# A change to a kernel

A Trainium2 kernel in raw Bass. Each change is traced through the code before it is run; then its result is given, and at the end why.

## The inputs

From the reference program:

~~~python
D_MODEL = 1024
BATCH = 1
SEQ = 1024
DEPTH = 2
N_MEM = 256
EPS = 1e-6
CHUNK = 64
CONV_W = 4
GLA_HEADS = 4
GLA_DK = 64
GLA_DV = 128
GLA_KEY = GLA_HEADS * GLA_DK
GLA_VAL = GLA_HEADS * GLA_DV
GLA_GATE_RANK = 16
GLA_GATE_NORM = 16.0
LRU_WIDTH = D_MODEL // 2
LRU_BLOCKS = 4
LRU_BLOCK = LRU_WIDTH // LRU_BLOCKS
LRU_C = 8.0
AB_IN = 2 * GLA_KEY + 2 * GLA_VAL + GLA_GATE_RANK + 2 * LRU_WIDTH
AB_MIX = GLA_VAL + LRU_WIDTH
GDN_HEADS = 8
GDN_DK = 128
GDN_DV = 128
GDN_KEY = GDN_HEADS * GDN_DK
GDN_VAL = GDN_HEADS * GDN_DV
GDN_CONV_CH = 2 * GDN_KEY + GDN_VAL
GDN_IN = GDN_CONV_CH + GDN_VAL + 2 * GDN_HEADS
XA_HEADS = 4
XA_DH = D_MODEL // XA_HEADS
D_FF = 4 * D_MODEL
N_EVEN = (DEPTH + 1) // 2
N_ODD = DEPTH // 2
kernel_name = "hybrid_gla_rglru_gdn_memxattn_block"
F32 = jnp.float32
~~~

The reference program's inputs, by name, type and shape:

~~~text
x: float32 [1, 1024, 1024]
mem: float32 [1, 256, 1024]
mix_pre_g: float32 [2, 1024]
mix_post_g: float32 [2, 1024]
ab_w_in: float32 [1, 1024, 2576]
gla_gk_w2: float32 [1, 16, 256]
gla_gk_b: float32 [1, 256]
gla_norm_g: float32 [1, 128]
lru_conv_w: float32 [1, 4, 512]
lru_conv_b: float32 [1, 512]
lru_w_a: float32 [1, 4, 128, 128]
lru_b_a: float32 [1, 512]
lru_w_x: float32 [1, 4, 128, 128]
lru_b_x: float32 [1, 512]
lru_lambda: float32 [1, 512]
ab_w_out: float32 [1, 1024, 1024]
gdn_w_in: float32 [1, 1024, 4112]
gdn_conv_w: float32 [1, 4, 3072]
gdn_a_log: float32 [1, 8]
gdn_dt_bias: float32 [1, 8]
gdn_norm_g: float32 [1, 128]
gdn_w_out: float32 [1, 1024, 1024]
xa_pre_g: float32 [2, 1024]
xa_mem_g: float32 [2, 1024]
xa_post_g: float32 [2, 1024]
xa_w_q: float32 [2, 1024, 1024]
xa_w_kv: float32 [2, 1024, 2048]
xa_w_o: float32 [2, 1024, 1024]
mlp_pre_g: float32 [2, 1024]
mlp_post_g: float32 [2, 1024]
mlp_w1: float32 [2, 1024, 4096]
mlp_w2: float32 [2, 4096, 1024]
~~~

## The kernel

This version passes the check below. Parts that the changes do not touch are left out, as marked.

~~~python
from contextlib import ExitStack
import concourse.bass as bass
from concourse import mybir
F32 = mybir.dt.float32
F32R = mybir.dt.float32r
U8 = mybir.dt.uint8
ALU = mybir.AluOpType
ACT = mybir.ActivationFunctionType
AX_X = mybir.AxisListType.X
ds = bass.ds
P = 128
D = 1024
SEQ = 1024
KT = D // P
HALF = 512
N_MEM = 256
CH = 128
# ... lines 18 to 24 left out
GDN_H = 8
XA_H = 4
XA_T = 2
MLP_G, MLP_T = 8, 4
CREDIT = 2
# ... lines 30 to 38 left out
        self.sem, self.names, self.next = sem, names.split(), 0
    def credit(self, eng):
        self.eng = eng
        eng.sem_inc(self.sem, self.AHEAD * len(self.names))
    def at(self, name, i=0):
        return (i + self.AHEAD) * len(self.names) + (self.names.index(name) + 1)
# ... lines 45 to 52 left out
        self.eng, self.sem, self.base, self.k = eng, sem, 0, 0
# ... lines 54 to 57 left out
    def loop(self, n, per, body):
        base, self.k = self.base + self.k, 0
        with self.eng.Fori(0, n) as i:
            self.base = i * per + base if per else base
            body(i)
            assert self.k == per, (self.k, per)
        self.base, self.k = base + n * per, 0
def schedule():
    plan, after = {}, []
    unit = 0
    def stage(name, blocks, extra=0):
        nonlocal unit
        plan[name] = (len(after), unit)
# ... lines 71 to 76 left out
    for layer in range(2):
# ... lines 78 to 89 left out
def build(nc, xT, memT, wstream, lru_w, gk_w2, pvec_in, consts_in, masks_in, outT):
    plan, after = schedule()
    NB = len(after)
    U_MLP = 3 * MLP_T
    base = (nc.sbuf_base + 63) // 64 * 64
    with ExitStack() as ctx:
        def place(name, kib, shape, dt):
            return nc.alloc_sbuf_tensor_at(name, shape, dt, offset=base + int(kib * 1024))
        def sem(name):
            return ctx.enter_context(nc.semaphore(name))
        hres = place("hres", 0, [P, KT, SEQ], F32)
        lin = place("lin", 0, [P, KT * SEQ], F32)
        act = place("act", 32, [P, KT, 2, SEQ], F32R)
        wraw = place("wraw", 96, [P, 2, D], F32)
        whl = place("whl", 104, [P, 2, 2, D], F32R)
# ... lines 105 to 108 left out
        work = place("work", 126, [P, 20, SEQ], F32)
        hid = place("hid", 126 + 8 * 4, [P, MLP_T, 2, SEQ], F32R)
        memhl = place("memhl", 126 + 12 * 4, [P, 2, KT * N_MEM], F32R)
        ps = ctx.enter_context(nc.psum_tensor("ps", [P, 8, HALF], F32))
# ... lines 113 to 118 left out
        def unit(t, n=1):
            return flat(work[:, t:t + n, :])
# ... lines 121 to 124 left out
        def tile(buf, t):
            return flat(buf[:, ds(t, 1), :])
        def part(t, hl):
            return act[:, ds(t, 1), hl, :].rearrange("p a n -> p (a n)")
        def bank(b, n=1):
            return flat(ps[:, b:b + n, :])
        def slot(u):
            return bank(2 * (u % 2), 2)
        def col(name, k=0):
            return pvec[:, ds(k + COL[name], 1)]
        def over(ap, n):
            return ap.unsqueeze(2).to_broadcast([P, ap.shape[1], n])
        def every(ap, n):
            return ap.unsqueeze(1).to_broadcast([P, n, ap.shape[1]])
# ... lines 139 to 144 stand in the diff
        const_in, x_in, m_in, lruw_in = sem("const_in"), sem("x_in"), sem("m_in"), sem("lruw_in")
        cols_set = sem("cols_set")
        act_chain, dve_chain = sem("act_chain"), sem("dve_chain")
        act_waits, dve_waits = sem("act_waits"), sem("dve_waits")
        sq_done, sq_used = sem("sq_done"), sem("sq_used")
        stat_done, rstd_ready = sem("stat_done"), sem("rstd_ready")
        xn_ready = sem("xn_ready")
        hi_ready, act_ready = sem("hi_ready"), sem("act_ready")
        h_new = sem("h_new")
        mem_sq, mem_ssq, mem_stat, mem_rstd = sem("mem_sq"), sem("mem_ssq"), sem("mem_stat"), sem("mem_rstd")
        mem_n, mem_hi, mem_ready = sem("mem_n"), sem("mem_hi"), sem("mem_ready")
        vt_done, v_ready = sem("vt_done"), sem("v_ready")
        head_ready = sem("head_ready")
# ... lines 158 to 165 stand in the diff
        gk_log, gk_part, gk_cum = sem("gk_log"), sem("gk_part"), sem("gk_cum")
        gprep = Steps(sem("gla_prep"), "sub")
        gpool = Steps(sem("gla_pool"), "E")
        gsel = Steps(sem("gla_select"), "m0 L0 m1 L1 m2 L2 m3 L3 S")
        gexp = Steps(sem("gla_exp"), "stage exp")
        gev = Steps(sem("gla_evac"), "tr o")
# ... lines 172 to 177 stand in the diff
            sem("ba_t"), sem("ba_copy"), sem("ba_sig"), sem("ba_x"), sem("ba_exp"), sem("ba_g"), sem("ba_cum"),
            sem("ba_done"))
        inv = range(LEVELS - 1)
        ppe = Steps(sem("gdn_prep_pe"), "grow kt nrm knt vt g qk z " +
# ... lines 182 to 184 left out
        fact = Steps(sem("gdn_fin_act"), "vn osq ro hi")
# ... lines 186 to 223 left out
            def body(i):
                for j in range(2):
                    prepare(2 * i + (j + 1), 1 - j)
                    finish(2 * i + j, j)
# ... lines 228 to 250 left out
        def _(pool):
            def split(n, arrived, hi_n, used):
                j = n % 2
                pool.wait_ge(unit_done, used)
                pool.wait_ge(w_in[j], arrived)
                nc.gpsimd.tensor_tensor(whl[:, j, 0, :], wraw[:, j, :], one_col.to_broadcast([P, D]),
                                        ALU.mult).then_inc(w_hi, 1)
                pool.wait_ge(w_hi, hi_n)
                nc.gpsimd.tensor_tensor(whl[:, j, 1, :], wraw[:, j, :], whl[:, j, 0, :].bitcast(F32),
# ... lines 260 to 277 stand in the diff
                              U_MLP * g + (after[n - 2] + CREDIT))
            def gla_prepare(c, j):
                tt = nc.gpsimd.tensor_tensor
                e, b = gla["E"][j], work[:, 16:18, ds(c * CH, CH)]
# ... lines 282 to 309 left out
            nc.gpsimd.memset(eps_col, EPS).then_inc(cols_set, 1)
            pool.wait_ge(cols_set, 2)
            run(plan["mix0a"][0], 9)
            run(plan["mix0b"][0], 12)
            pool.wait_ge(gk_cum, 2 * NCH)
            pool.wait_ge(lru_y, LRU_T)
            with pool.Fori(0, NCH // 2) as i:
                for j in range(2):
# ... lines 318 to 330 stand in the diff
            link = Chain(eng, act_chain)
            count = {"square": 0, "hi": 0, "norm": 0}
            def met():
                eng.sem_inc(act_waits, 1)
            def square(src, n0, i, j):
                eng.wait_ge(sq_used, 2 * i + (n0 + j + 1))
                met()
                A(unit(SQ + j), src, ACT.Square).then_inc(sq_done, 1)
            def squares_from(src, ready=None):
                n0 = KT * count["square"]
                count["square"] += 1
                def body(i):
                    for j in range(2):
                        if ready:
                            eng.wait_ge(ready[0], 2 * i + (ready[1] + j + 1))
                        square(src(2 * i + j), n0, i, j)
                link.loop(KT // 2, 0, body)
# ... lines 348 to 352 left out
            def hi_normed():
                n0 = KT * (count["norm_tiles"] if "norm_tiles" in count else 0)
                count["norm_tiles"] = n0 // KT + 1
                count["hi"] += 1
                def body(i):
                    for j in range(2):
                        eng.wait_ge(xn_ready, 2 * i + (n0 + j + 1))
                        met()
                        A(part(2 * i + j, 0), unit(SQ + j), ACT.Copy).then_inc(hi_ready, 1)
                link.loop(KT // 2, 0, body)
            def evacuate(u, u_static, out, func=ACT.Copy, **kw):
                eng.wait_ge(unit_done, u + (1 + CREDIT))
                return A(out, slot(u_static), func, **kw).then_inc(evac, 1)
            def out_epilogue(u0):
                n0 = KT * count["square"]
                count["square"] += 1
                def body(i):
                    for j in range(2):
                        eng.wait_ge(unit_done, 2 * i + (u0 + j + 1 + CREDIT))
                        square(slot(u0 + j), n0, i, j)
                        A(tile(work, 2 * i + j), slot(u0 + j), ACT.Copy).then_inc(evac, 1)
                link.loop(KT // 2, 0, body)
            def mem_norm(layer):
                eng.dma_start(unit(8, 2), memT).then_inc(m_in, 16)
                eng.wait_ge(m_in, 16 * (layer + 1))
                A(unit(10, 2), unit(8, 2), ACT.Square).then_inc(mem_sq, 1)
                eng.wait_ge(mem_stat, layer + 1)
                link(A(small[:, 0:N_MEM], bank(7)[:, 0:N_MEM], ACT.Ln, scale=1.0 / D, bias=eps_col))
# ... lines 381 to 388 stand in the diff
                eng.wait_ge(mem_ready, layer + 1)
                def body(i):
                    for j in range(2):
                        for k in (2 * j, 2 * j + 1):
                            eng.wait_ge(unit_done, 4 * i + (u0 + k + 1 + CREDIT))
# ... lines 394 to 405 stand in the diff
                mx, den = small[:, 256:264], small[:, 264:272]
                eng.wait_ge(v_ready, 4 * (layer + 1))
# ... lines 408 to 415 stand in the diff
                        eng.wait_ge(xpe.sem, xpe.at("T0", k) if e else xpe.at("T1", k - 1))
                        for j in range(4):
                            at = slice(j * N_MEM, (j + 1) * N_MEM)
                            last = A(p[:, at], bank(4, 2)[:, at], ACT.Exp, bias=mx[:, 4 * e + j:4 * e + j + 1],
                                     accum_out=den[:, 4 * e + j:4 * e + j + 1])
                        xact.done(last, f"E{e}", k)
                        eng.wait_ge(xpe.sem, xpe.at(f"T{e}", k))
                        xact.done(A(pt, bank(6, 2), ACT.Copy), f"P{e}", k)
                link.loop(XA_H, 0, body)
            def split_hi(layer):
                count["hi"] += 1
                eng.wait_ge(xdve.sem, xdve.at("O1", XA_H * (layer + 1) - 1))
                def body(i):
                    for j in range(2):
                        A(part(2 * i + j, 0), tile(work, 2 * i + j), ACT.Copy).then_inc(hi_ready, 1)
                link.loop(KT // 2, 0, body)
            def mlp(layer):
                u0 = plan[f"mlp{layer}"][1]
# ... lines 434 to 451 stand in the diff
                              tile(hres, 2 * i + j)).then_inc(out_done, 16)
            def mixer0():
                ua, ub = plan["mix0a"][1], plan["mix0b"][1]
                R, I = (lambda t: lin[:, t * SEQ:(t + 1) * SEQ]), (lambda t: lin[:, (4 + t) * SEQ:(5 + t) * SEQ])
                link(A(small[:, 284:288], pvec[:, COL["lru_lambda"]:COL["lru_lambda"] + 4], ACT.Abs))
                A(small[:, 284:288], small[:, 284:288], ACT.Exp, scale=-1.0).then_inc(lam_exp, 1)
# ... lines 458 to 504 left out
                    eng.wait_ge(gsel.sem, gsel.at("S", c - 2))
# ... lines 506 to 520 left out
                eng.wait_ge(gsel.sem, gsel.at("S", NCH - 1))
# ... lines 522 to 529 left out
                for h in range(GLA_H):
                    A(unit(4 + h), unit(4 + h), ACT.Exp, scale=-0.5).then_inc(o_rstd, 1)
                for h in range(GLA_H):
                    eng.wait_ge(o_n, h + 1)
                    A(part(LRU_T + h, 0), unit(8 + h), ACT.Copy).then_inc(hi_ready, 1)
                eng.wait_ge(act_ready, 2 * KT)
            def mixer1():
                u0 = plan["mix1"][1]
# ... lines 538 to 543 stand in the diff
                def body(h):
                    def silu(k, s, nth):
                        eng.wait_ge(conv_done, 3 * h + (k + 1))
                        eng.wait_ge(stored[s], 32 * h + (16 * nth + 16))
# ... lines 548 to 566 stand in the diff
                A(beta, ba[:, :, 0:GDN_H], ACT.Sigmoid).then_inc(ba_sig, 1)
# ... lines 568 to 572 left out
                for s in range(2):
                    eng.wait_ge(stored[s], 16 + 32 * GDN_H)
# ... lines 575 to 578 left out
                    eng.wait_ge(pdve.sem, pdve.at("at", p - 1))
# ... lines 580 to 656 left out
            eng.wait_ge(cols_set, 2)
# ... lines 658 to 660 left out
            hi_normed()
            mixer0()
            for layer in range(2):
# ... lines 664 to 688 stand in the diff
        @block.vector
        def _(eng):
            V = nc.vector
            TT, TS, STT = V.tensor_tensor, V.tensor_scalar, V.scalar_tensor_tensor
            link = Chain(eng, dve_chain)
            count = {"square": 0, "hi": 0, "norm": 0}
            def met():
                eng.sem_inc(dve_waits, 1)
            def add_square(n0, i, j):
                eng.wait_ge(sq_done, 2 * i + (n0 + j + 1))
                eng.wait_ge(sq_used, 2 * i + (n0 + j + CREDIT))
                TT(unit(SSQ), unit(SSQ), unit(SQ + j), ALU.add).then_inc(sq_used, 1)
            def sum_squares():
                n0 = KT * count["square"]
                count["square"] += 1
                link(V.memset(unit(SSQ), 0.0))
                def body(i):
                    for j in range(2):
                        add_square(n0, i, j)
                link.loop(KT // 2, 0, body)
            def wait_rstd():
                count["norm"] += 1
                eng.wait_ge(rstd_ready, count["norm"])
            def residual(gain, k0, squares=True):
                wait_rstd()
                n0 = KT * count["square"]
                if squares:
                    count["square"] += 1
                    link(V.memset(unit(SSQ), 0.0))
                def body(i):
                    for j in range(2):
                        m = tile(work, 2 * i + j)
                        link(STT(out=m, in0=m, scalar=col(gain, 2 * i + (k0 + j)), in1=unit(RSTD), op0=ALU.mult,
                                 op1=ALU.mult))
                    for j in range(2):
# ... lines 724 to 729 stand in the diff
            def lo_part(t, src, n0, i, j):
                eng.wait_ge(hi_ready, 2 * i + (n0 + j + 1))
                TT(part(t, 1), src, part(t, 0).bitcast(F32), ALU.subtract).then_inc(act_ready, 1)
                eng.wait_ge(act_ready, 2 * i + (n0 + j + 1))
            def normed(gain, k0):
                wait_rstd()
                n0 = KT * count["hi"]
                count["hi"] += 1
                def body(i):
                    for j in range(2):
                        STT(out=unit(SQ + j), in0=tile(hres, 2 * i + j), scalar=col(gain, 2 * i + (k0 + j)),
                            in1=unit(RSTD), op0=ALU.mult, op1=ALU.mult).then_inc(xn_ready, 1)
                    for j in range(2):
                        lo_part(2 * i + j, unit(SQ + j), n0, i, j)
                link.loop(KT // 2, 0, body)
# ... lines 745 to 765 left out
            def mem_norm(layer):
# ... lines 767 to 774 left out
                last.then_inc(mem_n, 1)
                eng.wait_ge(mem_hi, layer + 1)
                TT(memhl[:, 1, :], unit(8, 2), memhl[:, 0, :].bitcast(F32), ALU.subtract).then_inc(mem_ready, 1)
            def values(layer):
                eng.wait_ge(vt_done, layer + 1)
                for m in range(2):
                    for k in range(2):
                        V.tensor_copy(unit(12 + m)[:, k * HALF:(k + 1) * HALF], bank(4 + 2 * m + k)) \
# ... lines 783 to 788 stand in the diff
                    k = h + XA_H * layer
                    def maxima(e):
                        eng.wait_ge(xpe.sem, xpe.at(f"S{e}", k))
# ... lines 792 to 794 left out
                    def normalise(e):
                        eng.wait_ge(xact.sem, xact.at(f"E{e}", k))
                        r = rd[:, 4 * e:4 * e + 4]
                        link(V.reciprocal(r, den[:, 4 * e:4 * e + 4]))
                        xdve.done(TT(p4, p4, over(r, N_MEM), ALU.mult), f"N{e}", k)
                    def output(e):
# ... lines 801 to 806 stand in the diff
                    output(0)
                    normalise(1)
                    output(1)
                link.loop(XA_H, 4, body)
            def split_lo():
                n0 = KT * count["hi"]
                count["hi"] += 1
                def body(i):
                    for j in range(2):
                        lo_part(2 * i + j, tile(work, 2 * i + j), n0, i, j)
                link.loop(KT // 2, 0, body)
            def mlp(layer):
# ... lines 819 to 836 stand in the diff
                R, I = (lambda t: lin[:, t * SEQ:(t + 1) * SEQ]), (lambda t: lin[:, (4 + t) * SEQ:(5 + t) * SEQ])
# ... lines 838 to 902 left out
                    eng.wait_ge(gsel.sem, gsel.at("S", c - 1))
# ... lines 904 to 909 left out
                for h in range(GLA_H):
# ... lines 911 to 913 left out
                    TT(o, o, unit(12 + h), ALU.mult).then_inc(o_n, 1)
                for h in range(GLA_H):
                    eng.wait_ge(hi_ready, n0 + LRU_T + h + 1)
                    TT(part(LRU_T + h, 1), unit(8 + h), part(LRU_T + h, 0).bitcast(F32), ALU.subtract) \
# ... lines 918 to 930 stand in the diff
                eng.wait_ge(ba_t, 1)
                V.tensor_copy(grid(0, 16), heads_of(bank(4, 2))[:, :, 0:16]).then_inc(ba_copy, 1)
                eng.wait_ge(ba_copy, 1)
                dt = pvec[:, COL["gdn_dt_bias"]:COL["gdn_dt_bias"] + 8]
                TT(grid(128), grid(0, 16)[:, :, 8:16], every(dt, NCH), ALU.add).then_inc(ba_x, 1)
# ... lines 936 to 1065 left out
                for name in ("egl", "rkq"):
                    link(V.memset(gs[name], 0.0))
                gdn_chunks(link, prepare, finish, both, 6)
# ... lines 1069 to 1075 stand in the diff
            eng.wait_ge(x_in, 16)
            normed("mix_pre_g", 0)
            mixer0()
# ... lines 1079 to 1098 stand in the diff
        @block.tensor
        def _(eng):
            mm, tr = nc.tensor.matmul, nc.tensor.transpose
            link = Chain(eng, None)
            count = {"square": 0, "act": 0}
            def gemm(n, n_static, u, u_static, rhs=None, kts=KT, first=0, fresh=None, width=HALF, done=True):
                w = n_static % 2
                eng.wait_ge(w_split, n + (1 + CREDIT))
                eng.wait_ge(evac, u + 1)
                out = slot(u_static)
                halves = 2 if width == HALF else 1
                rhs = rhs or (lambda kt, hl, k: act[:, kt, hl, k * HALF:(k + 1) * HALF])
                for kt in range(kts):
                    if fresh:
                        eng.wait_ge(fresh[0], fresh[1] + (kt + 1))
                    for wp, xp in ((0, 0), (0, 1), (1, 0)):
                        for k in range(halves):
                            at = first + kt * P
# ... lines 1117 to 1122 stand in the diff
                    gemm(n0, n0, u0, u0, **kw)
                    gemm(n0 + 1, n0 + 1, u0 + 1, u0 + 1, **kw)
                    between()
                    n0, u0, cnt = n0 + 2, u0 + 2, cnt - 2
# ... lines 1127 to 1134 stand in the diff
                def body(i):
                    for j in range(2):
                        gemm(2 * i + (n0 + j), n0 + j, 2 * i + (u0 + j), u0 + j, **kw)
                link.loop(cnt // 2, 0, body)
                if cnt % 2:
                    gemm(n0 + cnt - 1, n0 + cnt - 1, u0 + cnt - 1, u0 + cnt - 1, **kw)
            def stats():
                count["square"] += 1
                eng.wait_ge(sq_used, KT * count["square"] + CREDIT)
                for k in range(2):
                    last = mm(bank(4 + k), ones, unit(SSQ)[:, k * HALF:(k + 1) * HALF], start=True, stop=True)
                last.then_inc(stat_done, 1)
# ... lines 1147 to 1154 left out
            def value_transposes(layer, norm):
# ... lines 1156 to 1158 left out
                for m in range(2):
                    for t in range(KT):
                        at = t * N_MEM + m * P
                        last = tr(bank(4 + 2 * m + t // 4)[:, (t % 4) * P:(t % 4 + 1) * P], vt[:, at:at + P], ident)
                last.then_inc(vt_done, 1)
            def attention(layer):
                n0, u0 = plan[f"xq{layer}"]
                q, kk = work[:, 10:12, :], unit(8, 2).rearrange("p (t m) -> p t m", m=N_MEM)
                vh = unit(SSQ)[:, 0:2 * N_MEM].rearrange("p (m d) -> p m d", m=2)
# ... lines 1168 to 1175 stand in the diff
                        for j in range(4):
                            for d in range(XA_T):
                                tok = e * HALF + j * P
                                last = mm(bank(4, 2)[:, j * N_MEM:(j + 1) * N_MEM], q[:, d, tok:tok + P],
# ... lines 1180 to 1189 left out
                    def weighted(e):
                        eng.wait_ge(xact.sem, xact.at(f"P{e}", k))
                        for d in range(XA_T):
                            for m in range(2):
                                last = mm(bank(6 + d), vh[:, m, d * P:(d + 1) * P], pt[:, m * HALF:(m + 1) * HALF],
                                          start=m == 0, stop=m == 1)
                        xpe.done(last, f"V{e}")
                    def next_q(d):
# ... lines 1198 to 1203 stand in the diff
                    eng.wait_ge(xact.sem, xact.at("E0", k))
# ... lines 1205 to 1209 left out
                link.loop(XA_H - 1, 0, lambda h: head(h, True))
                head(XA_H - 1, False)
            def mlp(layer):
                n0, u0 = plan[f"mlp{layer}"]
# ... lines 1214 to 1229 stand in the diff
                eng.wait_ge(lruw_in, 32)
                for t in range(LRU_T):
                    eng.wait_ge(lru_conv, t + 1)
                    for k in range(2):
                        u = ua + 9 + 2 * t + k
                        eng.wait_ge(evac, u + 1)
# ... lines 1236 to 1272 left out
                    eng.wait_ge(gsel.sem, gsel.at("S", c - 1))
# ... lines 1274 to 1286 left out
                def body(i):
                    for j in range(2):
                        chunk(2 * i + j, j)
                link.loop(NCH // 2, 0, body)
                eng.wait_ge(gsel.sem, gsel.at("S", NCH - 1))
                for h in range(GLA_H):
# ... lines 1293 to 1295 left out
                    for half in range(2):
                        at = slice(half * HALF, (half + 1) * HALF)
# ... lines 1298 to 1304 stand in the diff
                eng.wait_ge(ba_g, 1)
                mm(bank(6)[:, 0:64], tri, unit(6)[:, 512:576], start=True, stop=True).then_inc(ba_cum, 1)
                def on(steps, name, i):
                    eng.wait_ge(steps.sem, steps.at(name, i))
                def each(first_bank, lhs, rhs, hs=range(GDN_H), start=True, stop=True):
                    for h in hs:
                        last = mm(bank(first_bank + (h // 4 - hs[0] // 4))[:, (h % 4) * P:(h % 4 + 1) * P],
                                  lhs[:, h, :], rhs[:, h, :], start=start, stop=stop)
                    return last
                KN, KNT, R, M, AT, X, Z, Q, S, VN, KD, QG = (heads(t) for t in (7, 8, 9, 10, 11, 12, 13, 14, 15, 16,
# ... lines 1315 to 1400 left out
            eng.sem_inc(unit_done, CREDIT)
# ... lines 1402 to 1404 left out
            stats()
            mixer0()
# ... lines 1407 to 1413 stand in the diff
                project(f"out{layer}", KT, fresh=not layer, between=mem_stat_)
                stats()
# ... lines 1416 to 1426 stand in the diff
def host_arrays(x):
# ... lines 1428 to 1436 left out
    w_in, stream = x["ab_w_in"][0], []
# ... lines 1438 to 1441 left out
    for layer in range(2):
# ... lines 1443 to 1489 left out
~~~

## The check

Each version is built for the chip and then run in the instruction-level simulator with its race detector on. The run must end, and the outputs must be finite and agree with the reference within bounds. A version can fail by a data race, a semaphore race, a deadlock, NaN or inf, wrong values, a read of memory that it has not written, or a refusal by the build. The simulator fills memory that was never written with NaN and refuses most reads of bytes that still belong to an earlier tile.

## Change 1, to the kernel above

~~~diff
--- before.py
+++ after.py
@@ -139,6 +139,7 @@
         SQ, SSQ, RSTD = 16, 18, 19
         w_in = [sem("w_in0"), sem("w_in1")]
         w_hi = sem("w_hi")
+        w_hi_act = [sem("w_hi_act0"), sem("w_hi_act1")]
         w_split = sem("w_split")
         unit_done = sem("unit_done")
         evac = sem("evac")
@@ -158,8 +159,7 @@
         xpe = Steps(sem("xa_pe"), "S0 T0 S1 V0 T1 V1")
         xact = Steps(sem("xa_act"), "E0 P0 E1 P1")
         xdve = Steps(sem("xa_dve"), "M0 N0 M1 O0 N1 O1")
-        mlp_sq, hid_hi, hid_ready = sem("mlp_sq"), sem("hid_hi"), sem("hid_ready")
-        mlp_acc = sem("mlp_acc")
+        mlp_scaled, hid_hi, hid_ready = sem("mlp_scaled"), sem("hid_hi"), sem("hid_ready")
         lru_conv, lru_lam, lru_in = sem("lru_conv"), sem("lru_lam"), sem("lru_in")
         lam_exp, lru_decay, lru_gain, lru_root, lru_y = (sem("lam_exp"), sem("lru_decay"), sem("lru_gain"),
                                                          sem("lru_root"), sem("lru_y"))
@@ -172,6 +172,7 @@
         gpe = Steps(sem("gla_pe"), "tr L0 L1 L2 L3 o s")
         o_sq, o_stat, o_ln, o_rstd, o_n = (sem(f"o_{k}") for k in ("sq", "stat", "ln", "rstd", "n"))
         conv_done, silu_done = sem("conv_done"), sem("silu_done")
+        z_used = sem("z_used")
         stored = [sem("stored0"), sem("stored1")]
         loaded = [sem(f"loaded_{k}") for k in "qkvz"]
         ba_t, ba_copy, ba_sig, ba_x, ba_exp, ba_g, ba_cum, ba_done = (
@@ -260,18 +261,40 @@
                                         ALU.subtract).then_inc(w_split, 1)
             def one(n):
                 split(n, 16 * (n // 2 + 1), n + 1, (after[n - 2] if n >= 2 else n - 1) + CREDIT)
-            def run(n0, cnt):
+            def sum_squares(norm):
+                n0 = KT * norm
+                pool.wait_ge(rstd_ready, norm)
+                nc.gpsimd.memset(unit(SSQ), 0.0).then_inc(cols_set, 1)
+                sets[0] += 1
+                pool.wait_ge(cols_set, 2 + sets[0])
+                for t in range(KT):
+                    pool.wait_ge(sq_done, n0 + t + 1)
+                    nc.gpsimd.tensor_tensor(unit(SSQ), unit(SSQ), unit(SQ + t % 2), ALU.add).then_inc(sq_used, 1)
+                    pool.wait_ge(sq_used, n0 + t + 1 + CREDIT)
+            sets = [0]
+            def run(n0, cnt, between=None):
                 one(n0)
                 one(n0 + 1)
+                if between:
+                    between()
                 with pool.Fori(0, (cnt - 2) // 2) as i:
                     for n in (n0 + 2, n0 + 3):
                         split(n, 16 * i + 16 * (n // 2 + 1), 2 * i + (n + 1), 2 * i + (after[n - 2] + CREDIT))
                 for n in range(n0 + cnt // 2 * 2, n0 + cnt):
                     one(n)
-            def mlp(n0):
+            def run_lo(n0, cnt, layer):
+                with pool.Fori(0, cnt // 2) as i:
+                    for n in (n0, n0 + 1):
+                        pool.wait_ge(w_hi_act[n % 2], i + (cnt // 2 * layer + 1))
+                        nc.gpsimd.tensor_tensor(whl[:, n % 2, 1, :], wraw[:, n % 2, :],
+                                                whl[:, n % 2, 0, :].bitcast(F32), ALU.subtract).then_inc(w_split, 1)
+                pool.sem_inc(w_hi, cnt)
+            def mlp(n0, between):
                 per = 2 * MLP_T
                 for n in range(n0, n0 + per):
                     one(n)
+                    if n == n0 + 1:
+                        between()
                 with pool.Fori(0, MLP_G - 1) as g:
                     for n in range(n0 + per, n0 + 2 * per):
                         split(n, 8 * per * g + 16 * (n // 2 + 1), per * g + (n + 1),
@@ -318,13 +341,15 @@
                     gla_prepare(2 * i + j, j)
             for layer in range(2):
                 if layer:
-                    run(plan["mix1"][0], 4 * GDN_H + 1)
+                    run(plan["mix1"][0], 4 * GDN_H + 1, between=lambda: sum_squares(6))
                     with pool.Fori(0, NCH) as p:
                         gdn(p)
                 run(plan[f"out{layer}"][0], KT)
-                run(plan[f"kv{layer}"][0], 2 * KT)
-                run(plan[f"xq{layer}"][0], 2 * KT)
-                mlp(plan[f"mlp{layer}"][0])
+                one(plan[f"kv{layer}"][0])
+                one(plan[f"kv{layer}"][0] + 1)
+                run_lo(plan[f"kv{layer}"][0] + 2, 2 * KT, layer)
+                run(plan[f"xq{layer}"][0] + 2, 2 * KT - 2)
+                mlp(plan[f"mlp{layer}"][0], between=lambda: sum_squares(4 + 6 * layer))
         @block.scalar
         def _(eng):
             A = nc.scalar.activation
@@ -381,8 +406,21 @@
                 A(small[:, 0:N_MEM], small[:, 0:N_MEM], ACT.Exp, scale=-0.5).then_inc(mem_rstd, 1)
                 eng.wait_ge(mem_n, layer + 1)
                 A(memhl[:, 0, :], unit(8, 2), ACT.Copy).then_inc(mem_hi, 1)
-            def residual_squares_and_kv(layer, h0):
-                u0 = plan[f"kv{layer}"][1]
+            def parts_of_residual(gain, k0, h0):
+                n0 = KT * count["square"]
+                count["square"] += 1
+                def body(i):
+                    for j in range(2):
+                        residual_parts(gain, k0, h0, n0, i, j)
+                link.loop(KT // 2, 0, body)
+            def residual_parts(gain, k0, h0, n0, i, j):
+                h = tile(hres, 2 * i + j)
+                eng.wait_ge(h_new, 2 * i + (h0 + j + 1))
+                met()
+                A(part(2 * i + j, 0), h, ACT.Copy, scale=col(gain, 2 * i + (k0 + j))).then_inc(hi_ready, 1)
+                square(h, n0, i, j)
+            def residual_and_kv(layer, h0):
+                b0, u0 = plan[f"kv{layer}"]
                 n0 = KT * count["square"]
                 count["square"] += 1
                 kv = unit(8, 4).rearrange("p (t m) -> p t m", m=N_MEM)
@@ -394,12 +432,12 @@
                             met()
                             A(flat(kv[:, ds(4 * i + k, 1), :]), slot(u0 + k)[:, 0:N_MEM], ACT.Copy) \
                                 .then_inc(evac, 1)
-                        eng.wait_ge(h_new, 2 * i + (h0 + j + 1))
-                        square(tile(hres, 2 * i + j), n0, i, j)
+                            n = b0 + k + 2
+                            eng.wait_ge(w_in[n % 2], 32 * i + 16 * (n // 2 + 1))
+                            A(whl[:, n % 2, 0, :], wraw[:, n % 2, :], ACT.Copy).then_inc(w_hi_act[n % 2], 1)
+                        residual_parts("xa_pre_g", KT * layer, h0, n0, i, j)
                 link.loop(KT // 2, 0, body)
             def attention(layer):
-                u0 = plan[f"xq{layer}"][1]
-                qh = work[:, 10:12, :]
                 vh = unit(SSQ)[:, 0:2 * N_MEM].rearrange("p (m d) -> p m d", m=2)
                 v = work[:, 12:14, :]
                 p, pt = unit(14), unit(15)
@@ -408,8 +446,6 @@
                 def body(h):
                     k = h + XA_H * layer
                     eng.wait_ge(xpe.sem, xpe.at("V1", k - 1))
-                    for d in range(XA_T):
-                        evacuate(XA_T * h + (u0 + d), u0 + d, qh[:, d, :], scale=float(XA_T * P) ** -0.5)
                     A(vh, v[:, :, ds(h * N_MEM, N_MEM)], ACT.Copy).then_inc(head_ready, 1)
                     for e in range(2):
                         eng.wait_ge(xdve.sem, xdve.at(f"M{e}", k))
@@ -434,18 +470,14 @@
                 def body(g):
                     h0 = MLP_T * MLP_G * layer
                     for t in range(MLP_T):
-                        eng.wait_ge(mlp_acc, 2 * MLP_T * g + (2 * h0 + t + 1))
-                        evacuate(U_MLP * g + (u0 + t), u0 + t, unit(SQ + t), ACT.Relu)
-                    for t in range(MLP_T):
-                        eng.wait_ge(mlp_sq, MLP_T * g + (h0 + t + 1))
-                        A(hid[:, t, 0, :], unit(SQ + t), ACT.Copy).then_inc(hid_hi, 1)
-                    for t in range(2 * MLP_T):
-                        if t < MLP_T:
-                            eng.wait_ge(hid_ready, MLP_T * g + (h0 + t + 1))
-                        else:
-                            eng.wait_ge(mlp_acc, 2 * MLP_T * g + (2 * h0 + t + 1))
-                        evacuate(U_MLP * g + (u0 + MLP_T + t), u0 + MLP_T + t, unit(SQ + t % MLP_T))
-                link.loop(MLP_G, 0, body)
+                        eng.wait_ge(hid_ready, MLP_T * g + (h0 + t + 1))
+                        if t == 0:
+                            eng.wait_ge(evac, U_MLP * g + (u0 + CREDIT))
+                        evacuate(U_MLP * g + (u0 + t), u0 + t, unit(SQ + t % 2), ACT.Relu)
+                        eng.wait_ge(mlp_scaled, MLP_T * g + (h0 + t + 1))
+                        link(A(unit(SQ + t % 2), unit(SQ + t % 2), ACT.Square))
+                        A(hid[:, t, 0, :], unit(SQ + t % 2), ACT.Copy).then_inc(hid_hi, 1)
+                link.loop(MLP_G, MLP_T, body)
             def store_tile(i, j, h0):
                 eng.wait_ge(h_new, 2 * i + (h0 + j + 1))
                 eng.dma_start(outT[:, ds(2 * i + j, 1), :].rearrange("p a n -> p (a n)"),
@@ -538,6 +570,7 @@
                 eng.sem_inc(stored[0], 16)
                 eng.sem_inc(stored[1], 16)
                 eng.sem_inc(silu_done, 3)
+                eng.sem_inc(z_used, 1)
                 def store(kind, h, s):
                     eng.dma_start(qkvz[kind, ds(h, 1), :, :].rearrange("h p n -> (h p) n"),
                                   unit(2 + s)).then_inc(stored[s], 16)
@@ -548,19 +581,15 @@
                         A(unit(2 + s), unit(4 + k), ACT.Silu).then_inc(silu_done, 1)
                         eng.wait_ge(silu_done, 3 * h + (k + 1 + 3))
                         store(k, h, s)
-                    evacuate(4 * h + u0, u0, unit(0))
-                    evacuate(4 * h + (u0 + 1), u0 + 1, unit(1))
                     silu(0, 0, 0)
-                    evacuate(4 * h + (u0 + 2), u0 + 2, unit(0))
                     silu(1, 1, 0)
                     eng.wait_ge(stored[0], 32 * h + 32)
-                    evacuate(4 * h + (u0 + 3), u0 + 3, unit(2), ACT.Silu)
                     eng.wait_ge(evac, 4 * h + (u0 + 4 + CREDIT))
+                    A(unit(2), unit(8), ACT.Silu).then_inc(z_used, 1)
+                    eng.wait_ge(z_used, h + 2)
                     store(3, h, 0)
                     silu(2, 1, 1)
                 link.loop(GDN_H, 0, body)
-                ub = u0 + 4 * GDN_H
-                evacuate(ub, ub, unit(7))
                 eng.wait_ge(ba_copy, 1)
                 beta = small[:, 64:128].rearrange("p (c h) -> p c h", c=NCH)
                 ba = unit(6)[:, 0:128].rearrange("p (c k) -> p c k", c=NCH)
@@ -664,25 +693,22 @@
                 h0 = 3 * KT * layer
                 if layer:
                     rstd()
-                    squares_from(lambda t: tile(hres, t), (h_new, 2 * KT))
+                    parts_of_residual("mix_pre_g", KT, 2 * KT)
                     rstd()
-                    hi_normed()
                     mixer1()
                 mem_norm(layer)
                 out_epilogue(plan[f"out{layer}"][1])
                 rstd()
-                residual_squares_and_kv(layer, h0)
+                residual_and_kv(layer, h0)
                 rstd()
-                hi_normed()
                 attention(layer)
                 split_hi(layer)
                 out_epilogue(plan[f"xo{layer}"][1])
                 rstd()
-                squares_from(lambda t: tile(hres, t), (h_new, h0 + KT))
+                parts_of_residual("mlp_pre_g", KT * layer, h0 + KT)
                 rstd()
-                hi_normed()
                 mlp(layer)
-                eng.wait_ge(mlp_acc, 2 * (layer + 1) * MLP_T * MLP_G + MLP_T)
+                eng.wait_ge(evac, plan[f"mlp{layer}"][1] + U_MLP * MLP_G + CREDIT)
                 squares_from(lambda t: tile(work, t))
             rstd()
             link.loop(KT // 2, 0, lambda i: [store_tile(i, j, 5 * KT) for j in range(2)])
@@ -724,6 +750,28 @@
                         h = tile(hres, 2 * i + j)
                         TT(h, h, tile(work, 2 * i + j), ALU.add).then_inc(h_new, 1)
                     if squares:
+                        for j in range(2):
+                            add_square(n0, i, j)
+                link.loop(KT // 2, 2, body)
+            def residual_and_lo(gain, k0, pre_gain, pre_k0, add=False):
+                wait_rstd()
+                n0, nh = KT * count["square"], KT * count["hi"]
+                count["square"] += 1
+                count["hi"] += 1
+                if add:
+                    link(V.memset(unit(SSQ), 0.0))
+                def body(i):
+                    for j in range(2):
+                        m, h = tile(work, 2 * i + j), tile(hres, 2 * i + j)
+                        link(STT(out=m, in0=m, scalar=col(gain, 2 * i + (k0 + j)), in1=unit(RSTD), op0=ALU.mult,
+                                 op1=ALU.mult))
+                        TT(h, h, m, ALU.add).then_inc(h_new, 1)
+                    for j in range(2):
+                        eng.wait_ge(hi_ready, 2 * i + (nh + j + 1))
+                        STT(out=part(2 * i + j, 1), in0=tile(hres, 2 * i + j),
+                            scalar=col(pre_gain, 2 * i + (pre_k0 + j)), in1=part(2 * i + j, 0).bitcast(F32),
+                            op0=ALU.mult, op1=ALU.subtract).then_inc(act_ready, 1)
+                    if add:
                         for j in range(2):
                             add_square(n0, i, j)
                 link.loop(KT // 2, 2, body)
@@ -783,6 +831,7 @@
                             .then_inc(v_ready, 1)
             def attention(layer):
                 mx, den, rd = small[:, 256:264], small[:, 264:272], small[:, 272:280]
+                u0, qh = plan[f"xq{layer}"][1], work[:, 10:12, :]
                 s4 = bank(4, 2).rearrange("p (t m) -> p t m", t=4)
                 p4 = unit(14).rearrange("p (t m) -> p t m", t=4)
                 def body(h):
@@ -801,6 +850,11 @@
                         eng.wait_ge(xpe.sem, xpe.at(f"V{e}", k))
                         xdve.done(V.tensor_copy(work[:, ds(XA_T * h, XA_T), e * HALF:(e + 1) * HALF], ps[:, 6:8, :]),
                                   f"O{e}", k)
+                    eng.wait_ge(xpe.sem, xpe.at("S1", k - 1))
+                    for d in range(XA_T):
+                        eng.wait_ge(unit_done, XA_T * h + (u0 + d + 1 + CREDIT))
+                        STT(out=qh[:, d, :], in0=slot(u0 + d), scalar=float(XA_T * P) ** -0.5, in1=unit(RSTD),
+                            op0=ALU.mult, op1=ALU.mult).then_inc(evac, 1)
                     maxima(0)
                     normalise(0)
                     maxima(1)
@@ -819,18 +873,18 @@
                 u0 = plan[f"mlp{layer}"][1]
                 h0 = MLP_T * MLP_G * layer
                 link(V.memset(work[:, 0:8, :], 0.0))
+                wait_rstd()
                 def body(g):
                     for t in range(MLP_T):
+                        buf = unit(SQ + t % 2)
                         eng.wait_ge(evac, U_MLP * g + (u0 + t + 1 + CREDIT))
-                        TT(unit(SQ + t), unit(SQ + t), unit(SQ + t), ALU.mult).then_inc(mlp_sq, 1)
-                    for t in range(MLP_T):
+                        TT(buf, buf, unit(RSTD), ALU.mult).then_inc(mlp_scaled, 1)
                         eng.wait_ge(hid_hi, MLP_T * g + (h0 + t + 1))
-                        TT(hid[:, t, 1, :], unit(SQ + t), hid[:, t, 0, :].bitcast(F32), ALU.subtract) \
-                            .then_inc(hid_ready, 1)
+                        TT(hid[:, t, 1, :], buf, hid[:, t, 0, :].bitcast(F32), ALU.subtract).then_inc(hid_ready, 1)
+                    eng.wait_ge(evac, U_MLP * g + (u0 + MLP_T + CREDIT))
                     for t in range(2 * MLP_T):
-                        eng.wait_ge(evac, U_MLP * g + (u0 + MLP_T + t + 1 + CREDIT))
-                        eng.wait_ge(mlp_acc, 2 * MLP_T * g + (2 * h0 + t + MLP_T))
-                        TT(unit(t), unit(t), unit(SQ + t % MLP_T), ALU.add).then_inc(mlp_acc, 1)
+                        eng.wait_ge(unit_done, U_MLP * g + (u0 + MLP_T + t + 1 + CREDIT))
+                        TT(unit(t), unit(t), slot(u0 + MLP_T + t), ALU.add).then_inc(evac, 1)
                 link.loop(MLP_G, 0, body)
             def mixer0():
                 ua = plan["mix0a"][1]
@@ -918,13 +972,25 @@
                         .then_inc(act_ready, 1)
             def mixer1():
                 u0 = plan["mix1"][1]
+                wait_rstd()
+                def scaled(u, u_static, out):
+                    eng.wait_ge(unit_done, u + (1 + CREDIT))
+                    TT(out, slot(u_static), unit(RSTD), ALU.mult).then_inc(evac, 1)
                 def body(h):
-                    for k in range(3):
+                    for k in range(4):
+                        if k == 3:
+                            eng.wait_ge(z_used, h + 1)
+                            scaled(4 * h + (u0 + 3), u0 + 3, unit(8))
+                            continue
+                        scaled(4 * h + (u0 + k), u0 + k, unit(k % 2))
                         eng.wait_ge(evac, 4 * h + (u0 + k + 1 + CREDIT))
                         eng.wait_ge(silu_done, 3 * h + (k + 1))
                         convolve(unit(k % 2), unit(4 + k), lambda tap: col("gdn_conv_w", 4 * h + (32 * k + tap)),
                                  None, conv_done)
+                        eng.wait_ge(conv_done, 3 * h + (k + 1))
                 link.loop(GDN_H, 9, body)
+                ub = u0 + 4 * GDN_H
+                scaled(ub, ub, unit(7))
                 t6 = unit(6)
                 def grid(first, n=8):
                     return t6[:, first:first + NCH * n].rearrange("p (c k) -> p c k", c=NCH)
@@ -1069,7 +1135,7 @@
             for s in (xdve, gsel, pdve, fdve):
                 s.credit(eng)
             eng.sem_inc(sq_used, CREDIT)
-            eng.sem_inc(mlp_acc, MLP_T)
+            eng.sem_inc(hid_ready, CREDIT)
             eng.wait_ge(const_in, 48)
             link(V.tensor_copy(masks[:], unit(14, 2).rearrange("p (m n) -> p m n", n=P)))
             sum_squares()
@@ -1079,20 +1145,18 @@
             for layer in range(2):
                 k0 = KT * layer
                 if layer:
-                    residual("mlp_post_g", 0)
-                    normed("mix_pre_g", k0)
+                    residual_and_lo("mlp_post_g", 0, "mix_pre_g", k0)
                     mixer1()
                 mem_norm(layer)
                 sum_squares()
                 eng.wait_ge(x_in, 32)
-                residual("mix_post_g", k0)
-                normed("xa_pre_g", k0)
+                residual_and_lo("mix_post_g", k0, "xa_pre_g", k0, add=True)
                 values(layer)
+                wait_rstd()
                 attention(layer)
                 split_lo()
                 sum_squares()
-                residual("xa_post_g", k0)
-                normed("mlp_pre_g", k0)
+                residual_and_lo("xa_post_g", k0, "mlp_pre_g", k0)
                 mlp(layer)
                 sum_squares()
             residual("mlp_post_g", KT, squares=False)
@@ -1117,6 +1181,20 @@
                             last = mm(out[:, k * HALF:k * HALF + width], whl[:, w, wp, at:at + P], rhs(kt, xp, k),
                                       start=kt == wp == xp == 0, stop=kt == kts - 1 and wp == 1)
                 last.then_inc(unit_done, 1)
+            def fresh_pair(n, u, ready):
+                eng.wait_ge(w_split, n + 2 + CREDIT)
+                eng.wait_ge(evac, u + 2)
+                for kt in range(KT):
+                    eng.wait_ge(ready[0], ready[1] + kt + 1)
+                    for j in range(2):
+                        for wp, xp in ((0, 0), (0, 1), (1, 0)):
+                            for k in range(2):
+                                last = mm(slot(u + j)[:, k * HALF:(k + 1) * HALF],
+                                          whl[:, (n + j) % 2, wp, kt * P:(kt + 1) * P],
+                                          act[:, kt, xp, k * HALF:(k + 1) * HALF], start=kt == wp == xp == 0,
+                                          stop=kt == KT - 1 and wp == 1)
+                        if kt == KT - 1:
+                            last.then_inc(unit_done, 1)
             def project(name, cnt, fresh=True, between=None, **kw):
                 n0, u0 = plan[name]
                 if between and not fresh:
@@ -1127,8 +1205,7 @@
                 if fresh:
                     ready = (act_ready, KT * count["act"])
                     count["act"] += 1
-                    gemm(n0, n0, u0, u0, fresh=ready, **kw)
-                    gemm(n0 + 1, n0 + 1, u0 + 1, u0 + 1, **kw)
+                    fresh_pair(n0, u0, ready)
                     if between:
                         between()
                     n0, u0, cnt = n0 + 2, u0 + 2, cnt - 2
@@ -1168,8 +1245,9 @@
                 p, pt = unit(14), unit(15)
                 ready = (act_ready, KT * count["act"])
                 count["act"] += 1
-                gemm(n0, n0, u0, u0, fresh=ready)
-                gemm(n0 + 1, n0 + 1, u0 + 1, u0 + 1)
+                fresh_pair(n0, u0, ready)
+                eng.wait_ge(v_ready, 4 * (layer + 1))
+                stats()
                 def head(h, more):
                     k = h + XA_H * layer
                     def scores(e):
@@ -1198,6 +1276,7 @@
                         if more:
                             gemm(2 * h + (n0 + 2 + d), n0 + d, 2 * h + (u0 + 2 + d), u0 + d)
                     eng.wait_ge(head_ready, k + 1)
+                    eng.wait_ge(evac, XA_T * h + (u0 + XA_T + CREDIT))
                     scores(0)
                     next_q(0)
                     p_transposes(0)
@@ -1214,16 +1293,20 @@
                 ready = (act_ready, KT * count["act"])
                 count["act"] += 1
                 per = 2 * MLP_T
-                def body(g):
-                    for b in range(MLP_T):
-                        gemm(per * g + (n0 + b), n0 + b, U_MLP * g + (u0 + b), u0 + b, fresh=None if b else ready)
+                def body(g, first=False):
+                    if first:
+                        fresh_pair(n0, u0, ready)
+                        stats()
+                    for b in range(2 if first else 0, MLP_T):
+                        gemm(per * g + (n0 + b), n0 + b, U_MLP * g + (u0 + b), u0 + b)
                     for b in range(MLP_T):
                         for o in range(2):
                             n, u = n0 + MLP_T + b, u0 + MLP_T + 2 * b + o
                             gemm(per * g + n, n, U_MLP * g + u, u, kts=MLP_T, first=o * MLP_T * P,
                                  rhs=lambda kt, hl, k: hid[:, kt, hl, k * HALF:(k + 1) * HALF],
-                                 fresh=None if b or o else (hid_ready, MLP_T * g + MLP_T * MLP_G * layer))
-                link.loop(MLP_G, 0, body)
+                                 fresh=None if b or o else (hid_ready, MLP_T * g + (MLP_T * MLP_G * layer + CREDIT)))
+                body(0, first=True)
+                link.loop(MLP_G - 1, 0, lambda g: body(g + 1))
             def mixer0():
                 ua = plan["mix0a"][1]
                 project("mix0a", 9)
@@ -1298,7 +1381,7 @@
                         last = mm(bank(4 + 2 * (h % 2), 2)[:, at], ones, unit(4 + h)[:, at], start=True, stop=True)
                     last.then_inc(o_stat, 1)
             def mixer1():
-                project("mix1", 4 * GDN_H + 1)
+                project("mix1", 4 * GDN_H + 1, between=stats)
                 ub = plan["mix1"][1] + 4 * GDN_H
                 eng.wait_ge(evac, ub + 1 + CREDIT)
                 transposes(heads_of(bank(4, 2)), heads(7), NCH).then_inc(ba_t, 1)
@@ -1407,7 +1490,6 @@
             for layer in range(2):
                 if layer:
                     stats()
-                    stats()
                     mixer1()
                 if layer:
                     eng.wait_ge(fdve.sem, fdve.at("lo", NCH - 1))
@@ -1416,11 +1498,9 @@
                 eng.wait_ge(mem_ready, layer + 1)
                 project(f"kv{layer}", 2 * KT, fresh=False, width=N_MEM,
                         rhs=lambda kt, hl, k: memhl[:, hl, kt * N_MEM:(kt + 1) * N_MEM])
-                stats()
                 value_transposes(layer, count["square"])
                 attention(layer)
                 project(f"xo{layer}", KT)
-                stats()
                 stats()
                 mlp(layer)
             stats()
~~~

### Trace

1. Hunks, in order.
 - New semaphores `w_hi_act`, `mlp_scaled` and `z_used`; `mlp_sq` and `mlp_acc` are dropped.
 - Pool gains `sum_squares` (unit 18, `cols_set`, `sq_used`) and `run_lo`. `run` and `mlp` gain `between`.
 - ACT: `parts_of_residual`, `residual_parts`, `residual_and_kv` (which also writes weight hi parts), attention without the q evacuation, a new `mlp`, and a new `mixer1` with z in unit 8.
 - DVE: `residual_and_lo`, q evacuation with RSTD, MLP accumulation straight from PSUM, and `scaled` in `mixer1`. The `mlp_acc` credit becomes a `hid_ready` credit.
 - PE: `fresh_pair`; `stats` moves behind it in xq, mlp and mix1; `mlp` peels its first trip.

2. Norm numbering. PE runs six `stats` per layer: 0 input, 1 out0, 2 xa_pre, 3 xo, 4 mlp_pre, 5 mlp, 6 mix_pre, and so on.
 Pool takes 4, 10 (`4 + 6 * layer`) and 6. DVE `residual_and_lo` always counts a square, with the sums in DVE only for `add=True` (2 and 8).
 DVE `wait_rstd` counts: normed 1, mix_post 2, before attention 3, xa_post 4, mlp 5, mlp_post 6, mixer1 7. These agree with ACT's `rstd()` calls.

3. Do Pool and DVE both increment `sq_used` or write unit 18 unordered? `pool.wait_ge(rstd_ready, norm)` with norm 4 needs norm 3's rstd, hence PE's stats and all of DVE's sums. DVE's next sum, norm 5, comes after DVE's `wait_rstd` 5 in mlp, which covers its memset of unit 18, and its adds wait for `sq_done` squares that ACT issues after the norm 4 rstd. The memset is covered by `cols_set` at `2 + sets[0]`, and each add by `sq_used`. Ordered on both sides.

4. `run_lo` and the ACT split. For kv trip i, k, ACT waits `unit_done` of kv unit 4i+k, then writes `whl[:, n % 2, 0, :]` with n = b0+k+2. The slot's last reader is chunk n-2, which is that very unit.
 The arrival wait is `32 * i + 16 * (n // 2 + 1)`: four chunks per i, two per slot, 16 each.
 Pool waits `i + (8 * layer + 1)` on the parity semaphore: trip 0 needs 1, trip 7 needs 8, and layer 1 needs 9 to 16. ACT gives eight per parity per layer.
 Pool's `w_split` follows ACT's read of wraw, so a reload gated on `w_split` is safe; the sync engine's lines are left out. `pool.sem_inc(w_hi, cnt)` adds 16, so `one(xq+2)` finds n earlier increments and waits n+1. `run(..., 2*KT-2)` covers 2 + 12 chunks with no tail.

5. Can the kv phase deadlock? ACT waits kv units, weights, then `h_new`. DVE makes both `h_new` of a pair before waiting for `hi_ready`, then takes the squares. PE's kv needs `w_split`, which comes from ACT and Pool one trip earlier; the first two come from `one`. No cycle.

6. `fresh_pair`. It waits `w_split` n+4 and `evac` u+2, so both slots are free. For u=0 that is `evac` 2, the credit implied by the `+ CREDIT` waits elsewhere; its line is left out. Pool's `one(n0+1)` waits only on work before the pair. Slots u and u+1 are four distinct banks, each with one `start`, so no group clears another's bits. MATMULs complete in program order, so the two `unit_done` increments are right.

7. Attention. `stats` writes banks 4 and 5 after `v_ready`, so DVE has left them. `value_transposes` now gets a smaller `norm`; its own waits are left out. The previous norm is the right one for bank 4, since norm 2's stats come later.
 q: DVE waits `S1` of k-1, then `unit_done`, and writes units 10 and 11 times RSTD. These held V, but `vt_done` was waited for in `values`. PE scores wait `evac` at `XA_T*h + u0 + 2 + CREDIT`, and that implies `wait_rstd`, so ACT's reads of banks 4 and 5 are finished too. Unit 18 as `vh` is written by ACT after its own rstd has waited for stats.
 `next_q` needs the head's own q units evacuated, which they are. The STT has one PSUM input and one SBUF input: legal.

8. RSTD lifetime. Could norm 4's rstd overwrite unit 19 while DVE scales the residual? PE's stats follow `fresh_pair`, which needs all eight `act_ready`, and each follows DVE's STT. Same for norms 2 and 6.

9. MLP. ACT waits `hid_ready` at n+1 with credit 2, hence n-1 done, so the item two back that shared the buffer is finished. PE's base adds `CREDIT`, so kt=0 waits item 0 and kt=3 item 3.
 `link` is called four times per trip and `per` is `MLP_T` = 4. At t=0 ACT waits `U_MLP*g + u0 + CREDIT`: all twelve units of g-1 are evacuated, so hid is free and the `evac` increments of ACT and DVE do not mix.
 DVE's `unit(t)` read in trip g follows a wait on `evac` past every add of g-1, so no same-engine read is stale.
 relu(x)·rstd squared equals the reference because rstd is positive. Trips 1 to 7 run as `body(g + 1)`. ACT's final wait, u0+96+2, covers DVE's last add before the squares.

10. mix1. DVE order per head is q, k, v, z; ACT's is q, k, z, v. DVE's z waits `z_used` h+1: head 0 has the credit 1, head 7 needs seven silus. ACT's z waits `evac` 4h+4+CREDIT, then silu, then `z_used` h+2 before the store.
 DVE's v convolution waits `silu_done` 3h+3 with credit 3, so only earlier heads: no cycle. Reuse of `unit(k % 2)` waits `conv_done` 3h+k+1. The ba unit is scaled on DVE before PE's wait on ub+1+CREDIT. ACT's `ba_copy` wait holds ACT's later work behind that last RSTD read. Links remain nine, as the new TTs are not linked. `convolve` is left out; whether it uses unit 8 as scratch is unseen.

11. Handover of `evac` between engines. kv (ACT) to xq (DVE) passes `fresh_pair`'s u+2. xq to xo passes the head wait and u+2. mix1 (DVE) to out1 (ACT) passes ub+1+CREDIT. All ordered.

12. `residual_and_lo`: two links per trip, `per` 2. The lo STT reads h after ACT's `hi_ready`, which itself waited for `h_new`. `x_in` 32 still precedes the first add. ACT's Copy takes a [P,1] scale, which the Trainium skill allows for ACTIVATE (ScalarE: Activation LUTs).

13. Weighing. No fault was found. The riskiest new access is ACT's write of `whl` hi during kv; the `unit_done` wait just ahead of it closes it. Residual doubt sits in left-out lines. The forecast is a pass.

Verdict before the run: it passes the check (chance of passing: 77 in 100).

### Result

The version failed with a data race.

~~~text
RaceCondition: Single-core race (core 0)
WRITE(work_58) without proper synchronization with prior op READ(work_58) which is Activation instruction #510, but this WRITE is only synchronized with Activation instructions through #502.
Prior Instruction I-2288 : ACT Activation wait:S[stored1]>=R[Activation_tmp_2267] out=[dt.float32@work_58_set+3072:[[20480, 128], [1, 1024]]] in=[dt.float32@work_58_set+6144:[[20480, 128], [1, 1024]], 0, 1, 0] func=ActivationFunctionType.Silu  update:S[silu_done]++1
[cut]
~~~

## Trying a fix

The prior operation is an ACT Silu that writes `work` element 3072, `unit(3)`, and reads element 6144, `unit(6)`: `silu(2, 1, 1)`. The racing write is, as far as the printed lines show, DVE's `V.tensor_copy(grid(0, 16), ...)` into `unit(6)` behind the loop. Before the change ACT evacuated `ub` after its last Silu, so PE's `evac` wait and `ba_t` carried that order to DVE. Now `scaled(ub, ub, unit(7))` runs on DVE, and the chain says nothing of ACT. Head 7's v convolution waits only for `silu_done` 24, the credit 3 plus 21 Silus of heads 0 to 6; `z_used` 8 also ends at head 6. A repair must make DVE wait for all 24: `silu_done` 27. Waiting just before the copy leaves `scaled` and PE's transposes free.

~~~diff
--- before.py
+++ after.py
@@ -996,4 +996,5 @@
                     return t6[:, first:first + NCH * n].rearrange("p (c k) -> p c k", c=NCH)
                 eng.wait_ge(ba_t, 1)
+                eng.wait_ge(silu_done, 3 * GDN_H + 3)
                 V.tensor_copy(grid(0, 16), heads_of(bank(4, 2))[:, :, 0:16]).then_inc(ba_copy, 1)
                 eng.wait_ge(ba_copy, 1)
~~~

`silu_done` reaches exactly 3 + 3 * 8 = 27 when head 7's v Silu has finished reading `unit(6)`, so the copy and the later grid writes follow it. That Silu needs `conv_done` 24 and earlier stores, and DVE has issued all 24 convolutions by then, so no cycle arises. No count changes. The remaining risk is another order once carried by ACT's evacuations, most likely in the left-out gated-delta preparation, which this race could have hidden. Chance of passing: 79 in 100.

The patched version passed the check.

The message does not print the racing write, but the pass with a wait just ahead of this copy bears out that the race was there; the patched version was not run on a chip. The patch cures it: the added wait reaches the last Silu that reads `unit(6)` in the loop and no further. It gives up only the overlap of the copy with head 7's v Silu, which the kernel before the change did not have either. The forecast's order lost in left-out lines was a guess, and the check reported none.

## Why change 1 failed

An overwrite must be ordered after the earlier reader on the other engine, by a wait of its own or through a chain of waits. The rule comes from the code and the message. Before the change the ACT evacuation of the ba unit, queued behind the last silu, supplied it. The Trainium skill's architecture page calls unsynced concurrent access to the same memory a real hazard, so a chip could overwrite part of head 7's v input (not run).

The trace in hindsight. Step 10 went wrong. It closed the moved ba evacuation with "The ba unit is scaled on DVE before PE's wait on ub+1+CREDIT" and "ACT's `ba_copy` wait holds ACT's later work". That checks the data path and ACT's work after the copy, but not ACT's work before it.

The step did compute that head 7 needs only seven z silus, but did not ask which of head 7's silus DVE had waited for. The printed `t6 = unit(6)` and `unit(4 + k)` with k = 2 show the collision. Step 13 then named ACT's write of `whl` the riskiest access and put the residual doubt in left-out lines, though the racing read, the overwrite and the removed evacuation all stand in printed lines.

To carry over. When an evacuation moves from one engine to another, list which earlier reads on the old engine its increment used to cover, and check that each later overwrite of those buffers is still ordered, directly or through other engines, after the last such read, here the one in the last loop trip.
